# A change to a kernel

A Trainium2 kernel in raw Bass. Each change is traced through the code before it is run; then its result is given, and at the end why.

## The inputs

From the reference program:

~~~python
D_MODEL = 2048
BATCH = 1
SEQ = 256
DEPTH = 1
DEC_BATCH = 8
DEC_SEQ = 4
PAST_LEN = 2048
PAGE_SIZE = 128
D_MIX = D_MODEL
D_MLSTM = D_MIX // 2
N_HEADS = 4
HEAD_DIM = D_MLSTM // N_HEADS
D_CONV = D_MIX - D_MLSTM
CONV_WIDTH = 31
D_FF = 5632
CHUNK = 64
EPS = 1e-6
FFN_RES = 0.5
D_IN = 4 * D_MLSTM + 2 * D_CONV + 2 * N_HEADS
kernel_name = "hymba_mlstm_conformerconv_macaron_step"
_drawn_inputs = setup_inputs
def setup_inputs(seed: int = 0) -> dict:
    key = jax.random.key(seed)
    ks = iter(jax.random.split(key, 40))
    nrm = lambda shape, s: jax.random.normal(next(ks), shape, jnp.float32) * s
    gain = lambda shape: 1.0 + nrm(shape, 0.05)
    Lr = DEPTH
    b_f = jnp.broadcast_to(jnp.linspace(3.0, 6.0, N_HEADS, dtype=jnp.float32), (Lr, N_HEADS)) + nrm((Lr, N_HEADS), 0.01)
    return {
        "x_prompt": nrm((BATCH, SEQ, D_MODEL), 1.0),
        "x_sample": nrm((DEC_BATCH, DEC_SEQ, D_MODEL), 1.0),
        "state_mlstm_C": nrm((Lr, DEC_BATCH, N_HEADS, HEAD_DIM, HEAD_DIM), 0.1),
        "state_mlstm_n": nrm((Lr, DEC_BATCH, N_HEADS, HEAD_DIM), 0.1),
        "state_mlstm_m": nrm((Lr, DEC_BATCH, N_HEADS), 1.0),
        "state_conv": nrm((Lr, DEC_BATCH, CONV_WIDTH - 1, D_CONV), 0.5),
        "g_ffn1_pre": gain((Lr, D_MODEL)),
        "w_ffn1_gate": nrm((Lr, D_MODEL, D_FF), D_MODEL ** -0.5),
        "w_ffn1_up": nrm((Lr, D_MODEL, D_FF), D_MODEL ** -0.5),
        "w_ffn1_down": nrm((Lr, D_FF, D_MODEL), D_FF ** -0.5),
        "g_ffn1_post": gain((Lr, D_MODEL)),
        "g_mix_pre": gain((Lr, D_MODEL)),
        "w_in": nrm((Lr, D_MODEL, D_IN), D_MODEL ** -0.5),
        "b_igate": nrm((Lr, N_HEADS), 0.1),
        "b_fgate": b_f,
        "w_dw": nrm((Lr, CONV_WIDTH, D_CONV), CONV_WIDTH ** -0.5),
        "b_dw": nrm((Lr, D_CONV), 0.02),
        "g_conv_ln": gain((Lr, D_CONV)),
        "b_conv_ln": nrm((Lr, D_CONV), 0.02),
        "w_out": nrm((Lr, D_MIX, D_MODEL), D_MIX ** -0.5),
        "g_mix_post": gain((Lr, D_MODEL)),
        "g_ffn2_pre": gain((Lr, D_MODEL)),
        "w_ffn2_gate": nrm((Lr, D_MODEL, D_FF), D_MODEL ** -0.5),
        "w_ffn2_up": nrm((Lr, D_MODEL, D_FF), D_MODEL ** -0.5),
        "w_ffn2_down": nrm((Lr, D_FF, D_MODEL), D_FF ** -0.5),
        "g_ffn2_post": gain((Lr, D_MODEL)),
    }
def setup_inputs(seed=0):
    import zlib
    import numpy as np
    out = dict(_drawn_inputs(seed))
    spreads = {}
    factors = {'b_dw': 3.473, 'b_conv_ln': 7.614, 'g_ffn2_post': 3.455}
    for name, (base, spread) in spreads.items():
        noise = np.random.default_rng([zlib.crc32(name.encode()), seed]).standard_normal(out[name].shape)
        drawn = base * np.exp(spread * noise) if base else spread * noise
        out[name] = __import__('jax').numpy.asarray(drawn.astype(out[name].dtype))
    for name, factor in factors.items():
        out[name] = (out[name] * factor).astype(out[name].dtype)
    return out
~~~

## The kernel

This version passes the check below. Parts that the changes do not touch are left out, as marked.

~~~python
from contextlib import ExitStack
import concourse.bass as bass
import concourse.mybir as mybir
import numpy as np
F32 = mybir.dt.float32
F32R = mybir.dt.float32r
ALU = mybir.AluOpType
ACT = mybir.ActivationFunctionType
AX_X = mybir.AxisListType.X
P = 128
D_MODEL = 2048
D_FF = 5632
SEQ = 256
NB, NT = 8, 4
NS = NB * NT
TOK = SEQ + NS
H, DH = 4, 256
DC = DH // P
# ... lines 19 to 25 left out
CH = 8
# ... lines 27 to 39 left out
PIECES = FFN2_P + FFN_PIECES
# ... lines 41 to 46 left out
R_BM, R_EM, R_GK, R_WI, ROWS = 0, TOK, 2 * TOK, 3 * TOK, 3 * TOK + NS
PADT = 1 + SEQ + NB * (1 + NT)
UP_W = HIST + SEQ + NB * (HIST + NT)
NEW_C = HIST * (1 + NB)
def at(base, per, i):
    return base if i is None else i * per + base
class Chain:
    def __init__(self, eng, sem):
        self.eng, self.sem, self.base, self.k, self.i, self.per = eng, sem, 0, 0, None, 0
    def link(self, ins):
        ins.then_inc(self.sem, 1)
        self.k += 1
        self.eng.wait_ge(self.sem, at(self.base + self.k, self.per, self.i))
    def enter(self, i, per):
        self.base, self.k, self.i, self.per = self.base + self.k, 0, i, per
    def leave(self, times):
        assert self.k == self.per, (self.k, self.per)
        self.base, self.k, self.i, self.per = self.base + self.per * times, 0, None, 0
def hybrid_layer_kernel(nc, stream, x_in, vecs, gate_vec, c_in, n_in, conv_in,
                        y_out, cp_out, np_out, cs_out, ns_out, m_out, conv_out):
    with ExitStack() as ctx:
        def sb(name, shape, dt=F32):
            return ctx.enter_context(nc.sbuf_tensor(name, shape, dt))
        def sem(name):
            return ctx.enter_context(nc.semaphore(name))
# ... lines 72 to 78 left out
        ident = sb("ident", [P, P])
        rstd = sb("rstd", [P, TOK])
        rpost = sb("rpost", [P, TOK])
        ssq = sb("ssq", [P, TOK])
        sq = sb("sq", [P, 2, TOK])
        scr = sb("scr", [P, 7, TOK])
        arena = [-(-nc.sbuf_base // 32) * 32]
        pad_bytes = -(-4 * PADT // 32) * 32
        def place(name, shape, dt=F32, where=None):
            t = nc.alloc_sbuf_tensor_at(name, shape, dt, offset=where if where is not None else arena[0])
            if where is None:
                arena[0] += -(-4 * int(np.prod(shape[1:])) // 32) * 32
            return t
        xl = place("xl", [P, XC, TOK], F32R)
        mix_at = arena[0]
        hh = place("hh", [P, FF_HALVES[0], TOK], F32R)
        hl = place("hl", [P, FF_HALVES[0], TOK], F32R)
        y_at = arena[0]
        y = place("y", [P, XC, TOK])
        y_end = arena[0]
        assert arena[0] <= nc.sbuf_usable_end, arena
        arena[0] = mix_at
        mh = place("mh", [P, D_MLSTM // P, TOK], F32R)
        ml = place("ml", [P, D_MLSTM // P, TOK], F32R)
        qkvo = place("qkvo", [P, 4, DC, TOK])
        yc = place("yc", [P, CC, TOK])
        c_at = arena[0]
        C = place("C", [P, NB, DC, DH])
# ... lines 107 to 112 left out
        cpr = place("cpr", [P, DC, DH])
        rows = place("rows", [H, ROWS])
        rowc = place("rowc", [H, TOK])
        bc = place("bc", [P, ROWS])
        vtok = place("vtok", [P, 2, DH])
        ktg = place("ktg", [P, 2, DH])
# ... lines 119 to 125 stand in the diff
        newc = place("newc", [P, 2, NEW_C])
        wcur = place("wcur", [P, 2, TAPS])
        bcur = place("bcur", [P, 2])
        ysum = sq[:, 0, :]
        sel = place("sel", [H, P])
        colc = place("colc", [P, 4])
        cols = place("cols", [NS, 2])
        gkm = place("gkm", [NS, NB])
        mask = place("mask", [NS, NB])
        gv = place("gv", [H, 2 + NB])
        n0 = place("n0", [P, H, DC, NB])
# ... lines 137 to 147 stand in the diff
        landed = [sem(f"piece_landed{s}") for s in range(SLOTS)]
        x_landed = [sem(f"x_landed{c}") for c in range(4)]
        vec_landed, small_landed = sem("vec_landed"), sem("small_landed")
        hi_ready = sem("hi_ready")
        lo_ready = [sem("lo_ready_even"), sem("lo_ready_odd")]
        piece_done = sem("piece_done")
        tile_evicted = sem("tile_evicted")
        consts_ready = sem("consts_ready")
        x_hi, x_ready, x_new = sem("x_hi"), sem("x_ready"), sem("x_new")
        sq_ready, ssq_added, ssq_clear = sem("sq_ready"), sem("ssq_added"), sem("ssq_clear")
        norm_sum, norm_var, norm_sd = sem("norm_sum"), sem("norm_var"), sem("norm_sd")
        sig_ready, gated, h_f32, h_hi, h_ready = (sem("sig_ready"), sem("gated"), sem("h_f32"),
                                                  sem("h_hi"), sem("h_ready"))
        dve_chain, act_chain, pool_chain = sem("dve_chain"), sem("act_chain"), sem("pool_chain")
        pads_ready, az_ready, e_ready, e1_ready, ln_ready = (sem("pads_ready"), sem("az_ready"), sem("e_ready"),
                                                             sem("e1_ready"), sem("ln_ready"))
        args_ready, rows_ready, m_ready = sem("args_ready"), sem("rows_ready"), sem("m_ready")
        sel_ready, rowsT_done, bc_ready, col_ready = (sem("sel_ready"), sem("rowsT_done"), sem("bc_ready"),
                                                      sem("col_ready"))
        hist_landed, hist_ready, sigb_ready, u_ready = (sem("hist_landed"), sem("hist_ready"),
# ... lines 168 to 175 stand in the diff
        osig_ready, hm_ready, hm_hi, mix_ready, kg_ready, kg_read = (
            sem("osig_ready"), sem("hm_ready"), sem("hm_hi"), sem("mix_ready"), sem("kg_ready"), sem("kg_read"))
        c_landed, stored, out_stored, small_stored = (sem("c_landed"), sem("c_stored"), sem("out_stored"),
                                                      sem("small_stored"))
        ln_sum, ln_mu, ln_cent, ln_sq, ln_sqsum, ln_var, ln_sd = (
            sem("ln_sum"), sem("ln_mu"), sem("ln_cent"), sem("ln_sq"), sem("ln_sqsum"), sem("ln_var"), sem("ln_sd"))
        ln_yn, ln_z, ln_sig, ln_silu, ln_hi, conv_ready = (
            sem("ln_yn"), sem("ln_z"), sem("ln_sig"), sem("ln_silu"), sem("ln_hi"), sem("conv_ready"))
        nn_ready = sem("nn_ready")
# ... lines 185 to 188 left out
        def padded(row, k):
            if k == 0:
                return row[:, 1:1 + SEQ]
            return row[:, 1 + SEQ:PADT].rearrange("h (b t) -> h b t", b=NB)[:, :, 1:1 + NT]
        def resets(row):
            return row[:, 1 + SEQ:PADT].rearrange("h (b t) -> h b t", b=NB)[:, :, 0:1]
        def compact(row, k):
# ... lines 196 to 201 stand in the diff
            return upad[:, j, HIST + SEQ:UP_W].rearrange("p (b w) -> p b w", b=NB)[:, :, off:off + n]
        @block.sync
        def _(sp):
            sp.dma_start(vec[:, :], vecs).then_inc(vec_landed, 16)
            for c in range(0, XC, 4):
# ... lines 207 to 223 left out
        def _(pe):
# ... lines 225 to 229 left out
            def multiply(T, g, j, k, mov_hi, mov_lo, first, last):
# ... lines 231 to 235 left out
                return pe.matmul(out, wl, mov_hi[:, k, :], start=False, stop=last)
            def project(T, g, tper, gper, i, x_from=None):
                tile_start(T, tper, i)
                for n in range(XC // CH):
                    piece_start(g + n, gper, i)
                    for j in range(CH):
# ... lines 242 to 244 left out
                        last = multiply(T, g + n, j, k, xh, xl, k == 0, k == XC - 1)
                    last.then_inc(piece_done, 1)
            def column_sums(n, out, src):
                pe.matmul(out, ones[:, :], src, start=True, stop=True).then_inc(norm_sum, 1)
            def down(T, g, per_tile, tiles, n_chunks, tper, gper, i, h_from):
                for f in range(tiles * n_chunks):
# ... lines 251 to 256 left out
                    last = multiply(T + t, g + f // CH, f % CH, k, hh, hl, k == 0, k == n_chunks - 1)
                    if f % CH == CH - 1:
                        last.then_inc(piece_done, 1)
# ... lines 260 to 285 left out
            def broadcast_rows(h):
# ... lines 287 to 291 left out
                half = ROWS // 2
                pe.matmul(bank[5][:, 0:half], sel[:, :], rows[:, 0:half], start=True, stop=True).then_inc(rowsT_done, 1)
                pe.matmul(bank[6][:, 0:half], sel[:, :], rows[:, half:ROWS], start=True, stop=True).then_inc(rowsT_done, 1)
                I4 = ident[0:H, 0:H]
# ... lines 296 to 298 left out
                pe.transpose(bank[4][0:NS, 16:20], rowc[:, SEQ:TOK], I4)
                pe.transpose(bank[4][0:NS, 20:24], rows[:, R_GK + SEQ:R_GK + TOK], I4).then_inc(rowsT_done, 1)
            def to_token_major(h):
                pe.wait_ge(tile_evicted, at(HEAD_T + 8, HEAD_TILES, h))
                for j, src in enumerate((2, 1)):
                    for c in range(DC):
                        mm = pe.transpose(bank[7][0:NS, (2 * j + c) * P:(2 * j + c + 1) * P],
                                          qkvo[:, src, c, SEQ:TOK], ident[:, :])
                mm.then_inc(tr_done, 1)
                pe.wait_ge(bc_ready, at(2, 2, h))
                for b, src in ((5, 2), (6, 1)):
                    for t in range(2):
                        for c in range(DC):
                            mm = pe.transpose(bank[b][:, (2 * t + c) * P:(2 * t + c + 1) * P],
                                              qkvo[:, src, c, t * P:(t + 1) * P], ident[:, :])
                    mm.then_inc(tr_done, 1)
# ... lines 315 to 330 stand in the diff
                    out = bank[5 + b % 2]
                    for c in range(DC):
                        if b < NB:
                            mm = pe.matmul(out[:, c * DH:(c + 1) * DH], ksm[:, b, c * P:(c + 1) * P], vs[:, :],
                                           start=True, stop=True)
                        else:
                            for t in range(2):
                                mm = pe.matmul(out[:, c * DH:(c + 1) * DH], ktg[:, t, c * P:(c + 1) * P],
                                               vtok[:, t, :], start=(t == 0), stop=(t == 1))
                    mm.then_inc(cu_done, 1)
            def scores(h):
                pe.wait_ge(col_ready, at(1, 1, h))
                k, q = qkvo[:, 1, :, :], qkvo[:, 0, :, :]
                for lo, n, s, m, l in ((0, SEQ, 0, P, 0), (SEQ, P, P, P, P), (SEQ + P, NS, SEQ, NS, SEQ)):
                    for c in range(DC):
                        mm = pe.matmul(bank[4][0:m, lo:lo + n], k[:, c, s:s + m], q[:, c, l:l + n],
                                       start=(c == 0), stop=(c == DC - 1))
                mm.then_inc(sc_done, 1)
            def attend(h):
                pe.wait_ge(st_ready, at(1, 1, h))
                pe.wait_ge(qc_evicted, at(1, 1, h))
                out = bank[7]
                pe.matmul(out[:, 0:SEQ], ones[:, :], st[:, 0:SEQ], start=True, stop=False, skip_group_check=True)
                pe.matmul(out[:, P:SEQ], ones[:, :], st[:, SEQ:SEQ + P], start=False, stop=True, skip_group_check=True)
                pe.matmul(out[:, SEQ:TOK], ones[0:NS, :], st[0:NS, SEQ + P:SEQ + P + NS],
                          start=False, stop=False, skip_group_check=True)
                for c in range(DC):
                    mm = pe.matmul(out[:, SEQ:TOK], ones[:, :], qwn[:, c, :], start=False, stop=(c == DC - 1),
                                   skip_group_check=True)
                mm.then_inc(num_done, 1)
                pe.wait_ge(cu_evicted, at(NB + 1, NB + 1, h))
                for e in range(DC):
                    out = bank[5 + e]
                    pe.matmul(out[:, 0:SEQ], vtok[:, 0, e * P:(e + 1) * P], st[:, 0:SEQ], start=True, stop=False,
                              skip_group_check=True)
# ... lines 366 to 371 stand in the diff
                    project(HEAD_T + q, HEAD_P + 2 * q, HEAD_TILES, 2 * HEAD_TILES, h)
                    if q == 4:
                        broadcast_rows(h)
                    if q == 8:
# ... lines 376 to 382 left out
            def out_half(T, g, q, lo, i, conv_from=None):
                piece_start(g, 8, i)
                for j in range(CH):
                    if lo:
                        if conv_from is not None:
                            pe.wait_ge(conv_ready, conv_from + j + 1)
                        last = multiply_conv(T, g, j)
                    else:
                        last = multiply(T, g, j, j, mh, ml, j == 0, False)
                last.then_inc(piece_done, 1)
# ... lines 393 to 400 left out
            pe.wait_ge(st_ready, H)
            pe.matmul(bank[4][:, 0:TOK], ones[:, :], ysum, start=True, stop=True).then_inc(ln_sum, 1)
            pe.wait_ge(mix_ready, 2 * H)
            for q in range(4):
# ... lines 405 to 411 stand in the diff
                    mm.then_inc(ln_sqsum, 1)
            for q in range(4):
                out_half(OUT_T + q, OUT_P + 4 + q, q, True, None, 0 if q == 0 else None)
            with pe.Fori(1, XC // 4) as i:
# ... lines 416 to 426 left out
        def _(act):
            def split_hi(g, per=0, i=None):
# ... lines 429 to 433 left out
                act.activation(whi[:, g % SLOTS, :], raw[:, g % SLOTS, :], ACT.Copy).then_inc(hi_ready, 1)
            def square(src, n):
                if n >= 2:
                    act.wait_ge(ssq_added, n - 1)
                act.activation(sq[:, n % 2, :], src, ACT.Square).then_inc(sq_ready, 1)
            def norm_root(k, scale):
                act.wait_ge(norm_var, k + 1)
                act.activation(scr[:, 6, :], scr[:, 5, :], ACT.Sqrt, scale=scale).then_inc(norm_sd, 1)
            def x_operands(pre, n_new, n_sq):
                for c in range(XC):
# ... lines 444 to 447 left out
                    act.activation(xh[:, c, :], x[:, c, :], ACT.Copy, scale=gain(pre, c)).then_inc(x_hi, 1)
                    square(x[:, c, :], n_sq + c)
            def ffn(g, T, f_from, sq_from, norm_at):
                for half, n in enumerate(FF_HALVES):
                    def body(i, first):
                        for jj in range(2):
# ... lines 454 to 465 left out
                            act.activation(hh[:, jj if i is None else i * 2 + jj, :], scr[:, 4, :], ACT.Copy)\
# ... lines 467 to 475 left out
                    last = g + per * loops == PIECES
                    with act.Fori(0, loops - last) as i:
                        down_body(g, T, tiles, n, per, i, half, sq_from, 0)
                    if last:
# ... lines 480 to 482 left out
            def down_body(g, T, tiles, n, per, i, half, sq_from, d0):
                t = 0
                for p in range(per):
                    split_hi(g + p + LOOK, per, i)
                    if (p + 1) * CH >= (t + 1) * n:
                        if half == 1:
                            act.wait_ge(tile_evicted, at(T + t + 1, tiles, i))
                            act.wait_ge(ssq_added, at(sq_from + t - 1, tiles, i))
                            act.activation(sq[:, (sq_from + t) % 2, :], y[:, at(d0 + t, tiles, i), :],
# ... lines 492 to 504 left out
            act.activation(scr[0:H, 3, :], scr[0:H, 2, :], ACT.Exp, scale=-1.0).then_inc(e_ready, 1)
# ... lines 506 to 508 left out
            for k in range(2):
                act.activation(compact(rows[:, R_EM:R_EM + TOK], k), padded(mrun, k), ACT.Exp, scale=-1.0)\
                   .then_inc(rows_ready, 1)
            act.activation(rows[:, R_GK:R_GK + TOK], scr[0:H, 6, :], ACT.Exp).then_inc(rows_ready, 1)
            act.activation(rows[:, R_WI:ROWS], scr[0:H, 0, 0:NS], ACT.Exp).then_inc(rows_ready, 1)
            act.wait_ge(m_ready, 1)
            act.dma_start(m_out[:, 0:NT], mout[:, 0:NT]).then_inc(stored, 16)
            act.dma_start(m_out[:, NT:1 + NB], mout[:, NT:1 + NB]).then_inc(stored, 16)
            with act.Fori(0, H) as h:
                for q in range(HEAD_TILES):
# ... lines 519 to 526 left out
                    if q == 1:
                        act.wait_ge(hist_landed, at(16, 16, h))
                        for j in range(2):
                            act.activation(up_dec(j, HIST), hist[:, j, :].rearrange("p (b w) -> p b w", b=NB),
                                           ACT.Copy).then_inc(hist_ready, 1)
                    if q in (2, 4):
# ... lines 533 to 535 left out
                        act.activation(newc[:, j, 0:HIST], up_prompt(j, HIST, SEQ), ACT.Copy)
                        act.activation(newc[:, j, HIST:NEW_C].rearrange("p (b w) -> p b w", b=NB),
                                       up_dec(j, HIST, NT), ACT.Copy).then_inc(newc_ready, 1)
                    if q == 3:
                        act.dma_start(C[:, :, :, :], c_in[h]).then_inc(c_landed, 16)
                    if q == 4:
                        act.wait_ge(newc_ready, at(2, 2, h))
                        act.dma_start(conv_out[h], newc[:, :, :]).then_inc(stored, 16)
                        for k in range(2):
                            act.wait_ge(rowsT_done, at(k + 1, 3, h))
                            half = ROWS // 2
                            act.activation(bc[:, k * half:(k + 1) * half], bank[5 + k][:, 0:half], ACT.Copy)\
                               .then_inc(bc_ready, 1)
                    if q == 5:
                        act.wait_ge(bc_ready, at(2, 2, h))
                        act.wait_ge(col_ready, at(1, 1, h))
                        act.activation(wt[:, 0:SEQ], bc[:, R_BM:R_BM + SEQ], ACT.Exp, bias=colc[:, 0:1])
# ... lines 553 to 563 stand in the diff
                        act.wait_ge(cu_evicted, at(NB + 1, NB + 1, h))
                        act.dma_start(cs_out[h], C[:, :, :, :]).then_inc(stored, 16)
                        act.dma_start(cp_out[h], cpr[:, :, :]).then_inc(stored, 16)
            split_hi(OUT_P + 3)
            for c in range(CC):
# ... lines 569 to 573 left out
            for c in range(CC):
# ... lines 575 to 577 left out
                act.activation(sg8[:, c, :], yc[:, c, :], ACT.Sigmoid, scale=vec[:, V_GLN + c:V_GLN + c + 1],
                               bias=vec[:, V_BLN + c:V_BLN + c + 1]).then_inc(ln_sig, 1)
            for c in range(CC):
                act.wait_ge(ln_silu, c + 1)
                act.activation(xh[:, c, :], yc[:, c, :], ACT.Copy).then_inc(ln_hi, 1)
            for p in range(5, 7):
                split_hi(OUT_P + p)
            def out_body(i, i0):
                for p in range(8):
                    if i is not None or p >= 4:
                        split_hi(OUT_P + p + LOOK + 8 * i0, 8, i)
                    if p >= 4:
# ... lines 590 to 593 left out
                        act.activation(sq[:, n % 2, :], y[:, at(t + 4 * i0, 4, i), :], ACT.Square).then_inc(sq_ready, 1)
# ... lines 595 to 602 left out
        def _(dve):
            chain = Chain(dve, dve_chain)
            link = chain.link
# ... lines 606 to 611 left out
            def norm_factor(k, out):
                dve.wait_ge(norm_sum, k + 1)
                dve.tensor_scalar(scr[:, 5, :], bank[4][:, 0:TOK], 1.0 / D_MODEL, EPS, ALU.mult, ALU.add)\
                   .then_inc(norm_var, 1)
                dve.wait_ge(norm_sd, k + 1)
                link(dve.reciprocal(out[:, :], scr[:, 6, :]))
            def x_lo(pre, c, n_x):
                dve.wait_ge(x_hi, n_x + c + 1)
                dve.scalar_tensor_tensor(out=xl[:, c, :], in0=x[:, c, :], scalar=gain(pre, c),
                                         in1=xh[:, c, :].bitcast(F32), op0=ALU.mult, op1=ALU.subtract)\
                   .then_inc(x_ready, 1)
            def residual(post, pre, n_x, n_new):
                for c in range(XC + 1):
                    if c < XC:
                        link(dve.tensor_tensor(scr[:, c % 2, :], y[:, c, :], rpost[:, :], ALU.mult))
                        dve.scalar_tensor_tensor(out=x[:, c, :], in0=scr[:, c % 2, :], scalar=gain(post, c),
                                                 in1=x[:, c, :], op0=ALU.mult, op1=ALU.add).then_inc(x_new, 1)
                    if c and pre:
                        x_lo(pre, c - 1, n_x)
            def evict_scaled(T, tper, i, out, k=None):
                src = bank[T % 4][:, 0:TOK]
                if k is None:
                    ins = dve.tensor_tensor(out, src, rstd[:, :], ALU.mult)
                else:
                    ins = dve.scalar_tensor_tensor(out=out, in0=src, scalar=k, in1=rstd[:, :], op0=ALU.mult,
                                                   op1=ALU.mult)
                ins.then_inc(tile_evicted, 1)
                dve.wait_ge(tile_evicted, at(T + 1, tper, i))
            def ffn(g, T, f_from, norm_at):
                for half, n in enumerate(FF_HALVES):
                    def body(i, first):
                        for jj in range(2):
# ... lines 644 to 653 left out
                            dve.tensor_tensor(scr[:, 4, :], scr[:, 5 + jj, :], scr[:, 3, :], ALU.mult).then_inc(h_f32, 1)
# ... lines 655 to 674 left out
            def down_body(g, T, tiles, n, per, i, half, d0):
                t = 0
                for p in range(per):
                    split_lo(g + p + LOOK, per, i)
                    if (p + 1) * CH >= (t + 1) * n:
# ... lines 680 to 684 left out
                        else:
                            ins = dve.tensor_tensor(out, src, out, ALU.add)
# ... lines 687 to 694 left out
            norm_factor(1, rpost)
# ... lines 696 to 701 left out
            dve.tensor_tensor(g_in, gates[0:H, 0:TOK], rstd[0:H, :], ALU.mult)
            dve.tensor_tensor(g_f, gates[32:32 + H, 0:TOK], rstd[32:32 + H, :], ALU.mult).then_inc(tile_evicted, 1)
# ... lines 704 to 706 left out
            dve.tensor_scalar(g_in, g_in, gv[:, 0:1], None, ALU.add)
            link(dve.tensor_scalar(g_f, g_f, gv[:, 1:2], None, ALU.add))
            dve.scalar_tensor_tensor(out=g_az, in0=g_f, scalar=-1.0, in1=g_f, op0=ALU.mult, op1=ALU.max)\
               .then_inc(az_ready, 1)
            dve.wait_ge(e_ready, 1)
            dve.tensor_scalar(g_e, g_e, 1.0, None, ALU.add).then_inc(e1_ready, 1)
# ... lines 713 to 716 left out
            link(dve.scalar_tensor_tensor(out=g_lf, in0=g_f, scalar=0.0, in1=g_ln, op0=ALU.min, op1=ALU.subtract))
            for k in range(2):
                dve.tensor_copy(padded(lfb, k), compact(g_lf, k))
                last = dve.tensor_copy(padded(lfm, k), compact(g_lf, k))
            link(last)
            dve.tensor_tensor_scan(bsum[:, :], one[:, :], lfb[:, :], 0.0, ALU.mult, ALU.add)
            link(dve.tensor_tensor_scan(mrun[:, :], lfm[:, :], igp[:, :], 0.0, ALU.add, ALU.max))
            for k in range(2):
                dve.tensor_tensor(compact(rows[:, R_BM:R_BM + TOK], k), padded(bsum, k), padded(mrun, k), ALU.subtract)
                last = dve.tensor_tensor(compact(rowc[:, :], k), padded(igp, k), padded(bsum, k), ALU.subtract)
            link(last)
            dve.tensor_scalar(g_arg[:, 0:SEQ], rowc[:, 0:SEQ], rows[:, SEQ - 1:SEQ], None, ALU.add)
            bm_dec = compact(rows[:, R_BM:R_BM + TOK], 1)
            dve.tensor_tensor(compact(g_arg, 1), compact(rowc[:, :], 1),
                              bm_dec[:, :, NT - 1:NT].broadcast_to([H, NB, NT]), ALU.add)
            m0 = gv[:, 2:2 + NB].rearrange("h (b t) -> h b t", t=1)
            dve.tensor_tensor(g_in[:, 0:NS].rearrange("h (b t) -> h b t", b=NB), bm_dec,
                              m0.broadcast_to([H, NB, NT]), ALU.add).then_inc(args_ready, 1)
            dve.tensor_copy(mout[:, 0:1], mrun[:, SEQ:SEQ + 1])
            dve.tensor_copy(mout[:, 1:1 + NB].rearrange("h (b t) -> h b t", t=1),
                            padded(mrun, 1)[:, :, NT - 1:NT]).then_inc(m_ready, 1)
            def conv_taps(j, a, b):
                acc_p = scr[:, 3, 0:SEQ]
                acc_d = scr[:, 3, SEQ:TOK].rearrange("p (b t) -> p b t", b=NB)
                for k in range(a, b):
                    w = wcur[:, j, k:k + 1]
                    if k == 0:
                        dve.tensor_scalar(acc_p, up_prompt(j, SEQ), w, bcur[:, j:j + 1], ALU.mult, ALU.add)
                        ins = dve.tensor_scalar(acc_d, up_dec(j, NT), w, bcur[:, j:j + 1], ALU.mult, ALU.add)
                    else:
                        dve.scalar_tensor_tensor(out=acc_p, in0=up_prompt(j, SEQ, k), scalar=w, in1=acc_p,
                                                 op0=ALU.mult, op1=ALU.add)
# ... lines 749 to 755 stand in the diff
                for q in range(HEAD_TILES):
                    split_lo(HEAD_P + 2 * q + 4, 2 * HEAD_TILES, h)
                    dve.wait_ge(piece_done, at(HEAD_P + 2 * q + 2, 2 * HEAD_TILES, h))
                    T = HEAD_T + q
                    if q == 0:
# ... lines 761 to 764 left out
                        dve.tensor_scalar(sel[:, :], ones[0:H, :], ident[0:H, bass.ds(h, 1)], None,
                                          ALU.mult).then_inc(sel_ready, 1)
# ... lines 767 to 776 left out
                    elif q in (4, 5):
                        evict_scaled(T, HEAD_TILES, h, k_[:, q - 4, :], DH ** -0.5)
                        conv_taps(0, 16 + 8 * (q - 4), min(24 + 8 * (q - 4), TAPS))
                        if q == 4:
                            dve.wait_ge(rowsT_done, at(3, 3, h))
                            dve.tensor_copy(colc[:, :].rearrange("p (k o) -> p k o", o=1),
                                            bank[4][:, 0:4 * H].rearrange("p (k h) -> p k h", h=H)[:, :, bass.ds(h, 1)])
                            dve.tensor_copy(cols[:, :].rearrange("p (k o) -> p k o", o=1),
# ... lines 785 to 791 stand in the diff
                    elif q in (6, 7):
                        evict_scaled(T, HEAD_TILES, h, v_[:, q - 6, :])
                        dve.wait_ge(u_ready, at(2, 2, h))
                        conv_taps(1, 8 * (q - 6), 8 * (q - 5))
# ... lines 796 to 833 stand in the diff
                            if b < NB:
                                Cb = C[:, b, :, :].rearrange("p c e -> p (c e)")
                                g_st = bc[:, R_WI + b * NT + NT - 1:R_WI + (b + 1) * NT]
                                dve.scalar_tensor_tensor(out=Cb, in0=Cb, scalar=g_st, in1=src, op0=ALU.mult,
                                                         op1=ALU.add).then_inc(cu_evicted, 1)
# ... lines 839 to 845 left out
                        dve.tensor_tensor(st[:, 0:n], bank[4][:, 0:n], wt[:, 0:n], ALU.mult)
                        dve.tensor_tensor(st[0:NS, n:n + NS], bank[4][0:NS, n:n + NS], wt[0:NS, n:n + NS],
                                          ALU.mult).then_inc(st_ready, 1)
# ... lines 849 to 851 left out
                    else:
                        evict_scaled(T, HEAD_TILES, h, scr[:, 1, :])
                        dve.wait_ge(kg_ready, at(1, 1, h))
                        dve.tensor_reduce(nnp[:, bass.ds(h, 1), :].rearrange("p o c -> p (o c)"),
                                          scr[:, 5:7, 0:SEQ], AX_X, ALU.add)
                        link(dve.tensor_reduce(nred[:, :, :].rearrange("p c b -> p (c b)"),
                                               scr[:, 5:7, SEQ:TOK].rearrange("p c (b t) -> p c b t", b=NB), AX_X,
# ... lines 859 to 886 stand in the diff
                                              mh[:, h * DC + e, :].bitcast(F32), ALU.subtract).then_inc(mix_ready, 1)
            chain.leave(H)
            dve.wait_ge(ln_sum, 1)
            link(dve.tensor_scalar(scr[:, 0, :], bank[4][:, 0:TOK], 1.0 / D_CONV, None, ALU.mult))
# ... lines 891 to 893 left out
            dve.tensor_scalar(scr[:, 5, :], bank[5][:, 0:TOK], 1.0 / D_CONV, EPS, ALU.mult, ALU.add)\
               .then_inc(ln_var, 1)
            dve.wait_ge(ln_sd, 1)
            link(dve.reciprocal(scr[:, 1, :], scr[:, 6, :]))
            for c in range(CC):
                dve.tensor_tensor(yc[:, c, :], yc[:, c, :], scr[:, 1, :], ALU.mult).then_inc(ln_yn, 1)
                dve.wait_ge(ln_yn, c + 1)
                dve.tensor_scalar(sq8[:, c, :], yc[:, c, :], vec[:, V_GLN + c:V_GLN + c + 1],
                                  vec[:, V_BLN + c:V_BLN + c + 1], ALU.mult, ALU.add).then_inc(ln_z, 1)
# ... lines 903 to 920 left out
            norm_factor(3, rpost)
# ... lines 922 to 924 left out
            norm_factor(5, rpost)
            residual("g_ffn2_post", None, 0, 2 * XC)
        @block.gpsimd
        def _(pool):
# ... lines 929 to 939 left out
            def add_sq(n, per=0, i=None):
                pool.wait_ge(sq_ready, at(n + 1, per, i))
                pool.tensor_tensor(ssq[:, :], ssq[:, :], sq[:, n % 2, :], ALU.add).then_inc(ssq_added, 1)
                pool.wait_ge(ssq_added, at(n + 1, per, i))
            def ffn(g, T, f_from, sq_from, norm_at):
                for half, n in enumerate(FF_HALVES):
                    with pool.Fori(0, n // 2) as i:
                        for jj in range(2):
# ... lines 948 to 950 left out
                            pool.tensor_tensor(scr[:, 5 + jj, :], scr[:, jj, :], scr[:, 2, :], ALU.mult).then_inc(gated, 1)
# ... lines 952 to 971 left out
            pool.memset(ident[:, :], 0.0).then_inc(pool_chain, 1)
            pool.memset(ones[:, :], 1.0)
            pool.wait_ge(pool_chain, 1)
            pool.affine_select(out=ident[:, :], in_=ident[:, :], compare_op=ALU.not_equal, fill=1.0, base=0,
# ... lines 976 to 988 left out
            pool.memset(mask[:, :], 1.0)
# ... lines 990 to 995 left out
            pool.affine_select(out=mask[:, :], in_=mask[:, :], compare_op=ALU.is_ge, fill=0.0, base=0,
                               pattern=[[-NT, NB]], channel_multiplier=1).then_inc(pool_chain, 1)
            pool.wait_ge(pool_chain, 2)
            pool.affine_select(out=mask[:, :], in_=mask[:, :], compare_op=ALU.is_ge, fill=0.0, base=NT - 1,
                               pattern=[[NT, NB]], channel_multiplier=-1).then_inc(pads_ready, 1)
# ... lines 1001 to 1006 stand in the diff
                for q in range(HEAD_TILES):
                    split_lo(HEAD_P + 2 * q + 3, 2 * HEAD_TILES, h)
                    if q in (1, 3):
                        j = q // 2
                        pool.wait_ge(sigb_ready, at(j + 1, 2, h))
                        pool.wait_ge(hist_ready, at(2, 2, h))
                        pool.tensor_tensor(up_prompt(j, SEQ, HIST), scr[:, 0, 0:SEQ], scr[:, 2, 0:SEQ], ALU.mult)
                        pool.tensor_tensor(up_dec(j, NT, HIST),
                                           scr[:, 0, SEQ:TOK].rearrange("p (b t) -> p b t", b=NB),
                                           scr[:, 2, SEQ:TOK].rearrange("p (b t) -> p b t", b=NB), ALU.mult)\
                            .then_inc(u_ready, 1)
                    if q == 6:
# ... lines 1019 to 1021 left out
                        pool.tensor_tensor(scr[:, 5, :], qkvo[:, 1, 0, :], bc[:, R_GK:R_GK + TOK], ALU.mult)
# ... lines 1023 to 1025 left out
                        dec = wt[0:NS, SEQ + P:SEQ + P + NS].rearrange("p (b t) -> p b t", b=NB)
                        pool.affine_select(out=dec, in_=dec, compare_op=ALU.is_ge, fill=0.0, base=0,
                                           pattern=[[NT, NB], [1, NT]], channel_multiplier=-1).then_inc(pool_chain, 1)
                        pool.wait_ge(pool_chain, at(3, 1, h))
                        pool.tensor_tensor(scr[:, 6, :], qkvo[:, 1, 1, :], bc[:, R_GK:R_GK + TOK], ALU.mult)\
                            .then_inc(kg_ready, 1)
                        pool.affine_select(out=dec, in_=dec, compare_op=ALU.is_ge, fill=0.0, base=0,
                                           pattern=[[-NT, NB], [0, NT]], channel_multiplier=1).then_inc(w_ready, 1)
                    if q in (6, 10):
                        j = 0 if q == 6 else 1
                        pool.wait_ge(conv_done, at(j + 1, 2, h))
                        pool.tensor_tensor(ysum, ysum, yc[:, h * 2 + j, :], ALU.add).then_inc(ysum_added, 1)
# ... lines 1038 to 1044 stand in the diff
            pool.wait_ge(nn_ready, H)
            pool.dma_start(ns_out, nns[:, :, :, :]).then_inc(small_stored, 16)
            pool.dma_start(np_out, nnp[:, :, :]).then_inc(small_stored, 16)
            split_lo(OUT_P + 3)
            for c in range(CC):
                pool.wait_ge(ln_sig, c + 1)
                pool.wait_ge(ln_z, c + 1)
                pool.tensor_tensor(yc[:, c, :], sq8[:, c, :], sg8[:, c, :], ALU.mult).then_inc(ln_silu, 1)
# ... lines 1053 to 1082 left out
def kernel(**inputs):
# ... lines 1084 to 1093 left out
    for h in range(H):
        for c in range(2):
            tiles += [a0 + 2 * h + c, b0 + 2 * h + c]
        for base in (k0, v0, q0, o0):
            tiles += [base + DC * h, base + DC * h + 1]
# ... lines 1099 to 1106 left out
    assert len(stream) == PIECES
# ... lines 1108 to 1112 left out
    x_in = np.concatenate([_feature_major(a["x_prompt"][0]), _feature_major(a["x_sample"].reshape(NS, D_MODEL))], axis=2)
    gate_vec = np.concatenate([a["b_igate"].T, a["b_fgate"].T, a["state_mlstm_m"][0].T], axis=1)
    c_in = a["state_mlstm_C"][0].reshape(NB, H, DC, P, DH).transpose(1, 3, 0, 2, 4)
    n_in = a["state_mlstm_n"][0].reshape(NB, H, DC, P).transpose(3, 1, 2, 0)
# ... lines 1117 to 1138 left out
~~~

## The check

Each version is built for the chip and then run in the instruction-level simulator with its race detector on. The run must end, and the outputs must be finite and agree with the reference within bounds. A version can fail by a data race, a semaphore race, a deadlock, NaN or inf, wrong values, a read of memory that it has not written, or a refusal by the build. The simulator fills memory that was never written with NaN and refuses most reads of bytes that still belong to an earlier tile.

## Change 1, to the kernel above

~~~diff
--- before.py
+++ after.py
@@ -119,7 +119,6 @@
         vs = place("vs", [NS, DH])
         ksm = place("ksm", [NS, NB, DH])
         wt = place("wt", [P, SEQ + P + NS])
-        ks = place("ks", [NS, DH], F32, arena[0])
         st = place("st", [P, SEQ + P + NS])
         upad = place("upad", [P, 2, UP_W])
         hist = place("hist", [P, 2, NB * HIST])
@@ -137,11 +136,11 @@
         nns = place("nns", [P, H, DC, NB])
         nnp = place("nnp", [P, H, DC])
         nred = place("nred", [P, DC, NB])
-        qw = place("qw", [P, DC, NS])
         qwn = place("qwn", [P, DC, NS])
-        qcs = place("qcs", [P, DC, NS])
+        qct = place("qct", [NS, DH])
         mout = place("mout", [H, 1 + NB])
         assert arena[0] <= nc.sbuf_usable_end, (arena, nc.sbuf_usable_end)
+        print('FREE', nc.sbuf_usable_end-arena[0])
         sq8 = qkvo[:, :, :, :].rearrange("p a b t -> p (a b) t")
         sg8 = C[:, :, :, :].rearrange("p b c e -> p (b c e)")[:, 0:CC * TOK].rearrange("p (c t) -> p c t", c=CC)
         bank = [ctx.enter_context(nc.psum_tensor(f"bank{i}", [P, 512], F32)) for i in range(8)]
@@ -168,8 +167,8 @@
                                                         sem("sigb_ready"), sem("u_ready"))
         newc_ready, conv_done, ysum_added = sem("newc_ready"), sem("conv_done"), sem("ysum_added")
         w_exp, w_ready = sem("w_exp"), sem("w_ready")
-        tr_done, tr_evicted, ksm_ready, qw_ready = (sem("tr_done"), sem("tr_evicted"), sem("ksm_ready"),
-                                                    sem("qw_ready"))
+        tr_done, tr_evicted, gkm_ready, qw_ready, den_ready = (
+            sem("tr_done"), sem("tr_evicted"), sem("gkm_ready"), sem("qw_ready"), sem("den_ready"))
         qc_done, qc_evicted, cu_done, cu_evicted = (sem("qc_done"), sem("qc_evicted"), sem("cu_done"),
                                                     sem("cu_evicted"))
         sc_done, st_ready, num_done, hm_num = sem("sc_done"), sem("st_ready"), sem("num_done"), sem("hm_num")
@@ -196,6 +195,9 @@
             if k == 0:
                 return row[:, 0:SEQ]
             return row[:, SEQ:TOK].rearrange("h (b t) -> h b t", b=NB)
+        assert NB * (NS + NT) <= TOK and DC == 2
+        qm = (sq[:, 1, 0:NB * (NS + NT)], rpost[:, 0:NB * (NS + NT)])
+        qw = [q.rearrange("p (b w) -> p b w", b=NB)[:, :, 0:NT] for q in qm]
         def up_prompt(j, n, off=0):
             return upad[:, j, off:off + n]
         def up_dec(j, n, off=0):
@@ -315,16 +317,13 @@
             def query_memory(h):
                 pe.wait_ge(c_landed, at(16, 16, h))
                 pe.wait_ge(qw_ready, at(1, 1, h))
-                pe.wait_ge(tr_evicted, at(3, 3, h))
-                for e in range(DC):
-                    for b in range(NB):
-                        for c in range(DC):
-                            mm = pe.matmul(bank[7][:, e * NS + b * NT:e * NS + (b + 1) * NT],
-                                           C[:, b, c, e * P:(e + 1) * P], qw[:, c, b * NT:(b + 1) * NT],
-                                           start=(c == 0), stop=(c == DC - 1))
+                pe.wait_ge(tr_evicted, at(2, 2, h))
+                for b in range(NB):
+                    for c in range(DC):
+                        mm = pe.matmul(bank[7][0:NS, 0:DH], qm[c][:, b * NS:(b + 1) * NS], C[:, b, c, :],
+                                       start=(b + c == 0), stop=(b + c == NB + DC - 2))
                 mm.then_inc(qc_done, 1)
             def update_memory(h):
-                pe.wait_ge(ksm_ready, at(1, 1, h))
                 for b in range(NB + 1):
                     if b >= 2:
                         pe.wait_ge(cu_evicted, at(b - 1, NB + 1, h))
@@ -366,6 +365,8 @@
                     pe.matmul(out[:, P:SEQ], vtok[:, 1, e * P:(e + 1) * P], st[:, SEQ:SEQ + P], start=False,
                               stop=True, skip_group_check=True)
                     pe.matmul(out[:, SEQ:TOK], vs[:, e * P:(e + 1) * P], st[0:NS, SEQ + P:SEQ + P + NS],
+                              start=False, stop=False, skip_group_check=True)
+                    pe.matmul(out[:, SEQ:TOK], qct[:, e * P:(e + 1) * P], ident[0:NS, 0:NS],
                               start=False, stop=True, skip_group_check=True).then_inc(num_done, 1)
             with pe.Fori(0, H) as h:
                 for q in range(HEAD_TILES):
@@ -405,7 +406,7 @@
                 tile_start(OUT_T + q, 0, None)
                 out_half(OUT_T + q, OUT_P + q, q, False, None)
                 if q == 0:
-                    pe.wait_ge(hm_num, 3 * H)
+                    pe.wait_ge(hm_num, 2 * H)
                     for c in range(CC):
                         pe.wait_ge(ln_sq, c + 1)
                         mm = pe.matmul(bank[5][:, 0:TOK], ones[:, :], sq8[:, c, :], start=(c == 0), stop=(c == CC - 1))
@@ -553,11 +554,31 @@
                         act.activation(wt[:, SEQ:SEQ + P], bc[:, R_BM + P:R_BM + SEQ], ACT.Exp, bias=colc[:, 1:2])
                         act.activation(wt[0:NS, SEQ + P:SEQ + P + NS], bc[0:NS, R_BM + SEQ:R_BM + TOK], ACT.Exp,
                                        bias=cols[:, 0:1]).then_inc(w_exp, 1)
+                    if q == 8:
+                        act.wait_ge(tr_done, at(1, 3, h))
+                        act.activation(vs[:, :], bank[7][0:NS, 0:DH], ACT.Copy)
+                        act.wait_ge(gkm_ready, at(1, 1, h))
+                        for b in range(NB):
+                            last = act.activation(ksm[:, b, :], bank[7][0:NS, DH:2 * DH], ACT.Copy,
+                                                  scale=gkm[:, b:b + 1])
+                        last.then_inc(tr_evicted, 1)
+                    if q == 9:
+                        act.wait_ge(tr_done, at(3, 3, h))
+                        act.activation(vtok[:, :, :].rearrange("p t e -> p (t e)"), bank[5][:, :], ACT.Copy)
+                        for t in range(2):
+                            last = act.activation(ktg[:, t, :], bank[6][:, t * DH:(t + 1) * DH], ACT.Copy,
+                                                  scale=colc[:, 2 + t:3 + t])
+                        last.then_inc(tr_evicted, 1)
                     if q in (10, 11):
                         o = q - 10
                         act.wait_ge(tile_evicted, at(HEAD_T + q + 1, HEAD_TILES, h))
                         act.activation(qkvo[:, 3, o, :], scr[:, o, :], ACT.Sigmoid).then_inc(osig_ready, 1)
+                    if q == 10:
+                        act.wait_ge(qc_done, at(1, 1, h))
+                        act.activation(qct[:, :], bank[7][0:NS, 0:DH], ACT.Copy).then_inc(qc_evicted, 1)
                     if q == 11:
+                        act.wait_ge(num_done, at(1, 3, h))
+                        act.activation(scr[:, 2, :], bank[7][:, 0:TOK], ACT.Abs).then_inc(den_ready, 1)
                         for e in range(DC):
                             act.wait_ge(hm_ready, at(e + 1, 2, h))
                             act.activation(mh[:, h * DC + e, :], scr[:, 4 + e, :], ACT.Copy).then_inc(hm_hi, 1)
@@ -749,7 +770,7 @@
                         ins = dve.scalar_tensor_tensor(out=acc_d, in0=up_dec(j, NT, k), scalar=w, in1=acc_d,
                                                        op0=ALU.mult, op1=ALU.add)
                     link(ins)
-            HEAD_LINKS = 72
+            HEAD_LINKS = 67
             with dve.Fori(0, H) as h:
                 chain.enter(h, HEAD_LINKS)
                 k_, v_ = qkvo[:, 1, :, :], qkvo[:, 2, :, :]
@@ -785,7 +806,8 @@
                                             bank[4][0:NS, 4 * H:6 * H].rearrange("p (k h) -> p k h", h=H)
                                             [:, :, bass.ds(h, 1)]).then_inc(col_ready, 1)
                             dve.wait_ge(col_ready, at(1, 1, h))
-                            dve.tensor_scalar(gkm[:, :], mask[:, :], cols[:, 1:2], None, ALU.mult)
+                            dve.tensor_scalar(gkm[:, :], mask[:, :], cols[:, 1:2], None, ALU.mult)\
+                                .then_inc(gkm_ready, 1)
                         else:
                             dve.tensor_copy(yc[:, h * 2, :], scr[:, 3, :]).then_inc(conv_done, 1)
                             dve.wait_ge(conv_done, at(1, 2, h))
@@ -796,38 +818,24 @@
                     elif q in (8, 9):
                         evict_scaled(T, HEAD_TILES, h, qkvo[:, 0, q - 8, :])
                         if q == 8:
-                            dve.wait_ge(tr_done, at(1, 3, h))
-                            dve.tensor_copy(vs[:, :], bank[7][0:NS, 0:DH])
-                            dve.tensor_copy(ks[:, :], bank[7][0:NS, DH:2 * DH]).then_inc(tr_evicted, 1)
-                            dve.wait_ge(tr_done, at(2, 3, h))
-                            dve.tensor_copy(vtok[:, :, :].rearrange("p t e -> p (t e)"), bank[5][:, :])\
-                               .then_inc(tr_evicted, 1)
-                            dve.wait_ge(tr_done, at(3, 3, h))
-                            dve.tensor_scalar(ktg[:, 0, :], bank[6][:, 0:DH], colc[:, 2:3], None, ALU.mult)
-                            dve.tensor_scalar(ktg[:, 1, :], bank[6][:, DH:2 * DH], colc[:, 3:4], None, ALU.mult)\
-                               .then_inc(tr_evicted, 1)
-                            dve.wait_ge(tr_evicted, at(3, 3, h))
-                            for b in range(NB):
-                                last = dve.tensor_scalar(ksm[:, b, :], ks[:, :], gkm[:, b:b + 1], None, ALU.mult)
-                            last.then_inc(ksm_ready, 1)
                             conv_taps(1, 16, 20)
                         else:
                             dve.wait_ge(bc_ready, at(2, 2, h))
-                            wi = bc[:, R_WI:ROWS].rearrange("p (o t) -> p o t", o=1).broadcast_to([P, DC, NS])
-                            link(dve.tensor_tensor(qw[:, :, :], qkvo[:, 0, :, SEQ:TOK], wi, ALU.mult))
+                            wi = bc[:, R_WI:ROWS].rearrange("p (b t) -> p b t", b=NB)
+                            for c in range(DC):
+                                last = dve.tensor_tensor(
+                                    qw[c], qkvo[:, 0, c, SEQ:TOK].rearrange("p (b t) -> p b t", b=NB), wi, ALU.mult)
+                            link(last)
                             for c in range(DC):
                                 last = dve.tensor_tensor(
                                     qwn[:, c, :].rearrange("p (b t) -> p b t", b=NB),
-                                    qw[:, c, :].rearrange("p (b t) -> p b t", b=NB),
+                                    qw[c],
                                     n0[:, bass.ds(h, 1), c, :].rearrange("p o b -> p b o").broadcast_to([P, NB, NT]),
                                     ALU.mult)
                             last.then_inc(qw_ready, 1)
                             conv_taps(1, 20, 26)
                     elif q == 10:
                         evict_scaled(T, HEAD_TILES, h, scr[:, 0, :])
-                        dve.wait_ge(qc_done, at(1, 1, h))
-                        dve.tensor_copy(qcs[:, :, :].rearrange("p c t -> p (c t)"), bank[7][:, 0:DC * NS])\
-                           .then_inc(qc_evicted, 1)
                         for b in range(NB + 1):
                             dve.wait_ge(cu_done, at(b + 1, NB + 1, h))
                             src = bank[5 + b % 2][:, :]
@@ -859,28 +867,21 @@
                                                ALU.add))
                         g_st = bc[:, R_WI:ROWS].rearrange("p (b t) -> p b t", b=NB)[:, :, NT - 1:NT]
                         for c in range(DC):
-                            last = dve.tensor_tensor(scr[:, 2, c * NB:(c + 1) * NB],
+                            last = dve.tensor_tensor(scr[:, 3, c * NB:(c + 1) * NB],
                                                      n0[:, bass.ds(h, 1), c, :].rearrange("p o b -> p (o b)"),
                                                      g_st.rearrange("p b t -> p (b t)"), ALU.mult)
                         link(last)
                         dve.tensor_tensor(nns[:, bass.ds(h, 1), :, :].rearrange("p o c b -> p (o c b)"),
-                                          scr[:, 2, 0:DC * NB], nred[:, :, :].rearrange("p c b -> p (c b)"), ALU.add)\
+                                          scr[:, 3, 0:DC * NB], nred[:, :, :].rearrange("p c b -> p (c b)"), ALU.add)\
                            .then_inc(nn_ready, 1)
                         dve.wait_ge(nn_ready, at(1, 1, h))
-                        dve.wait_ge(num_done, at(1, 3, h))
-                        link(dve.tensor_copy(scr[:, 2, :], bank[7][:, 0:TOK]))
-                        link(dve.scalar_tensor_tensor(out=scr[:, 2, :], in0=scr[:, 2, :], scalar=-1.0,
-                                                      in1=scr[:, 2, :], op0=ALU.mult, op1=ALU.max))
+                        dve.wait_ge(den_ready, at(1, 1, h))
                         link(dve.tensor_tensor(scr[:, 2, :], scr[:, 2, :], bc[:, R_EM:R_EM + TOK], ALU.max))
-                        dve.reciprocal(scr[:, 2, :], scr[:, 2, :]).then_inc(hm_num, 1)
+                        link(dve.reciprocal(scr[:, 2, :], scr[:, 2, :]))
                         for e in range(DC):
                             dve.wait_ge(num_done, at(e + 2, 3, h))
-                            dve.wait_ge(hm_num, at(e + 1, 3, h))
-                            link(dve.tensor_copy(scr[:, 4 + e, :], bank[5 + e][:, 0:TOK]))
-                            link(dve.tensor_tensor(scr[:, 4 + e, SEQ:TOK], scr[:, 4 + e, SEQ:TOK], qcs[:, e, :],
-                                                   ALU.add))
-                            dve.tensor_tensor(scr[:, 4 + e, :], scr[:, 4 + e, :], scr[:, 2, :], ALU.mult)\
-                               .then_inc(hm_num, 1)
+                            dve.tensor_tensor(scr[:, 4 + e, :], bank[5 + e][:, 0:TOK], scr[:, 2, :], ALU.mult)\
+                                .then_inc(hm_num, 1)
                         for e in range(DC):
                             dve.wait_ge(hm_hi, at(e + 1, 2, h))
                             dve.tensor_tensor(ml[:, h * DC + e, :], scr[:, 4 + e, :],
@@ -1001,6 +1002,8 @@
             for c in range(XC):
                 add_sq(2 * XC + c)
             pool.memset(ysum, 0.0)
+            for q in qm:
+                pool.memset(q, 0.0)
             split_lo(GATE_P + 3)
             clear_ssq(3)
             with pool.Fori(0, H) as h:
@@ -1038,7 +1041,7 @@
                         pool.wait_ge(ysum_added, at(j + 1, 2, h))
                     if q == 11:
                         for e in range(DC):
-                            pool.wait_ge(hm_num, at(e + 2, 3, h))
+                            pool.wait_ge(hm_num, at(e + 1, 2, h))
                             pool.wait_ge(osig_ready, at(e + 1, 2, h))
                             pool.tensor_tensor(scr[:, 4 + e, :], scr[:, 4 + e, :], qkvo[:, 3, e, :], ALU.mult)\
                                 .then_inc(hm_ready, 1)
~~~

### Trace

1. The hunks in order.
 - `ks` (placed over `st`), `qw` and `qcs` go. `qct` [32, 256] arrives, and a `print` is added.
 - `ksm_ready` becomes `gkm_ready`, and `den_ready` is new.
 - `qm` is a pair of views on `sq[:, 1, :]` and `rpost`; `qw[c]` is a strided view of each.
 - `query_memory` becomes 16 matmuls into `bank[7][0:NS, 0:DH]`, waiting `tr_evicted` 2 per head. `update_memory` loses `ksm_ready`.
 - `attend` gains a matmul of `qct` with `ident` per `e`. PE's wait on `hm_num` becomes `2 * H`.
 - ScalarE takes the evictions of banks 7, 5 and 6, the `qct` copy and an Abs of bank 7.
 - VectorE: `HEAD_LINKS` 67, `gkm_ready`, evictions removed, `qw[c]` written, scratch moved to `scr[:, 3]`, the tail shortened.
 - GpSimd: memsets of `qm`, and `hm_num` at `e + 1` of 2.

2. Space and shapes. `qw` and `qcs` cost 256 bytes each per partition and `qct` costs 1024, so growth is 512 bytes; `ks` was an alias and frees nothing. The total needs left-out lines, so no sum can be formed. The assert gives 8·(32+4) = 288 ≤ TOK = 288, and DC is 256/128 = 2.

3. Does the padded view yield a block layout? `qw[c]` writes column 36b + t with t in 0..3, and the matmul reads 32b..32b+31, so the query sits at 4b + t within block b. For b = 0 that is 0..3, for b = 3 it is 12..15, for b = 7 it is 28..31. A neighbour lands at 4b + 36 or beyond (b+1), or at 4b − 33 or below (b−1), which is −5 at b = 7. Each block therefore holds only its own four tokens, and the other columns must be zero. `start` holds only at b = c = 0; `stop` needs b + c = 8, which is only (7, 1). The result is [token, e] summed over c, the same contraction as before.

4. Who zeroes `qm`, and is that ordered? `pool.memset(q, 0.0)` follows `add_sq(2 * XC + c)`, whose last n is 47, slot 1, and which waits on its own `ssq_added`. ScalarE's square 47 is complete through `sq_ready`. For `rpost`, VectorE's reads in `residual` are linked before `x_new`. The lines in which ScalarE waits on `x_new` are left out; it squares the new `x`, and `sq_ready` for c = 15 then follows all sixteen reads. Between there and the heads no norm write to `rpost` is printed: k = 1 comes before, k = 3 and k = 5 after.
 The memsets carry no increment. Does VectorE's q == 9 write follow them? VectorE waits `u_ready` at q == 6, from a later Pool instruction. The Trainium skill page on GPSIMD says completion needs every core, and each core takes instructions in turn, so the later completion covers the memsets. Closed. VectorE rewrites only the same four columns per block in each head, so the zeros survive.

5. `attend`. The added matmul has lhsT [32, 128] and moving ident [32, 32], giving out[e, t] = qct[t, e]. In bank 5+e the first matmul has start=True, so the Trainium skill's PSUM page has the whole bank's bits cleared on those quadrants. Columns SEQ:TOK are then overwritten by the `vs` matmul and added to by `qct`. This replaces the addition of `qcs`. `qct` is ready because `attend` waits `qc_evicted`.

6. Bank 7. The transposes write v at 0:256 and k at 256:512, then `tr_done` 1; ScalarE reads both and increments `tr_evicted`. `query_memory` waits for 2, so bank 7 and banks 5 and 6 are all read, and `vs`, `ksm`, `vtok`, `ktg` are written, because ScalarE increments in order. Then `qc_done`, the `qct` copy, `qc_evicted`, `attend` into bank 7, `num_done` 1, Abs. The next head's transposes must follow the Abs: `den_ready` reaches VectorE, which only later raises the `tile_evicted` that `to_token_major` awaits. Closed.

7. Removed waits. `update_memory` no longer waits `ksm_ready`, and VectorE at q == 10 no longer waits `qc_done` before writing C. Both hold only if the query precedes the update on PE. The calls are left out, but the old code settles it: VectorE waited `qc_done` before any `cu_done`, while update b ≥ 2 waits `cu_evicted` from that VectorE code. An update placed first would have hung the passing kernel. The Trainium skill has matmuls complete in program order, so `cu_done` 1 covers all query reads of C and `qm`. Closed.

8. ScalarE deadlock. At q == 8 it waits `tr_done` 1 (PE after project 8, needing the q = 7 eviction) and `gkm_ready` (VectorE q == 4). At q == 9 it waits `tr_done` 3, which needs its own `bc_ready` from q == 4. At q == 10 it waits the q = 10 eviction, then `qc_done`, which needs `qw_ready` from VectorE q == 9 and `tr_evicted` 2 already given. After the loop it splits `OUT_P + 3`, so it runs through piece 2q+4 at q; VectorE's split of 2q+4 needs no later trip. At q == 11 the Abs waits `num_done` 1, needing `st_ready`, `qc_evicted` and `cu_evicted`, all from q == 10 code. No cycle appears.

9. `scr[:, 2]`. Earlier use is the conv gate, read by Pool before `u_ready`, which VectorE waits on before the evictions ScalarE awaits. VectorE's n0 product used slot 2 and would now collide with the Abs, but it moved to `scr[:, 3]`. The taps run to 31 with q == 9 ending at 26; the remaining taps and the copy to `yc` are unprinted, but Pool awaits that copy's `conv_done` in each head and VectorE's printed q == 11 branch does not hold the copy, so VectorE issues it before the q == 11 branch. In-place max and reciprocal are linked. The next head's gate write follows ScalarE's wait on `hm_ready` 2, hence both reads of slot 2.

10. Counts. Links lost: copy, negate-max, and two per `e` (4), six in all; gained: reciprocal, one. 72 − 5 = 67. `hm_num` is now 2 per head; Pool waits e+1 of 2, PE 2·4. An unprinted waiter on `hm_num` cannot be excluded.

11. Legality. ScalarE Copy with a [P, 1] scale is already used through `gain`. VectorE's tail multiply takes one PSUM input. The Trainium skill lists abs in every table set. `colc` is ready, since ScalarE awaited `col_ready` at q == 5. Next-head writes of `gkm` and `colc` follow ScalarE's reads through `tr_evicted`, PE and VectorE.

12. No fault is found in the printed lines. The riskiest new access is the query read of zero-padded `sq` and `rpost` beside VectorE's update of C; it closes by `dve.wait_ge(cu_done, at(b + 1, NB + 1, h))` and PE program order. The forecast is a pass, with the space assert and left-out waiters as residual risk.

Verdict before the run: it passes the check (chance of passing: 83 in 100).

### Result

The version passed the check.

## Why change 1 passed

A near version failed with a data race:

~~~text
RaceCondition: Single-core race (core 0)
WRITE(scr) without proper synchronization with prior op WRITE(scr) which is Activation instruction #504, but this WRITE is only synchronized with Activation instructions through #502.
Prior Instruction I-5630 : ACT Activation wait:S[num_done]>=R[Activation_tmp_5509] out=[dt.float32@scr_set+576:[[2016, 128], [1, 288]]] in=[dt.float32@bank7_set:[[512, 128], [1, 288]], 0, 1, 0] func=ActivationFunctionType.Abs  update:S[den_ready]++1
[cut]
~~~

From that version to this one:

~~~diff
--- before.py
+++ after.py
@@ -868,10 +868,10 @@
                         g_st = bc[:, R_WI:ROWS].rearrange("p (b t) -> p b t", b=NB)[:, :, NT - 1:NT]
                         for c in range(DC):
-                            last = dve.tensor_tensor(scr[:, 2, c * NB:(c + 1) * NB],
+                            last = dve.tensor_tensor(scr[:, 3, c * NB:(c + 1) * NB],
                                                      n0[:, bass.ds(h, 1), c, :].rearrange("p o b -> p (o b)"),
                                                      g_st.rearrange("p b t -> p (b t)"), ALU.mult)
                         link(last)
                         dve.tensor_tensor(nns[:, bass.ds(h, 1), :, :].rearrange("p o c b -> p (o c b)"),
-                                          scr[:, 2, 0:DC * NB], nred[:, :, :].rearrange("p c b -> p (c b)"), ALU.add)\
+                                          scr[:, 3, 0:DC * NB], nred[:, :, :].rearrange("p c b -> p (c b)"), ALU.add)\
                            .then_inc(nn_ready, 1)
                         dve.wait_ge(nn_ready, at(1, 1, h))
~~~

The easiest place to break was slot 2 of `scr`. The change makes ScalarE write it at q == 11: `act.activation(scr[:, 2, :], bank[7][:, 0:TOK], ACT.Abs)`, held by `num_done` 1 and, earlier in ScalarE's own order, by the `tile_evicted` wait for the q == 11 eviction. `num_done` 1 needs `st_ready`, which VectorE raises at q == 10, so the Abs may run at any point of VectorE's q == 11 branch after `evict_scaled` and up to `dve.wait_ge(den_ready, at(1, 1, h))`.

In the near version VectorE still put the `n0` product into `scr[:, 2, c * NB:(c + 1) * NB]`, ahead of that wait. The message names the Abs as the prior write, at offset 576 = 2·288, which is slot 2. The printed part gives no id for the later write, but this product is the only write to `scr` that the repair changes, so it is the product. Two engines then write the same 16 columns with nothing ordering them.

The passing version uses `scr[:, 3, ...]`. Slot 3 is VectorE's own convolution accumulator, so the product stays on one engine, and in that branch VectorE first touches slot 2 after `den_ready`. The old kernel was protected because VectorE itself copied `bank[7]` into slot 2, after the product and after its own waits, `link(last)` and the one on `nn_ready`.

The rule comes from the message: a write needs synchronization with another engine's earlier write to the same bytes. The near version was not run on a chip.

The trace in hindsight. Step 9 decided it: slot 2 "would now collide with the Abs, but it moved to `scr[:, 3]`" is exactly the near version's fault.

One detail in step 8 holds only indirectly: `num_done` 1 "needing `st_ready`, `qc_evicted` and `cu_evicted`". In `attend` the first `num_done` increment precedes `pe.wait_ge(cu_evicted, at(NB + 1, NB + 1, h))`, so `attend` itself waits only on the first two before it. The `cu_evicted` values are still needed, because VectorE raises `st_ready` after its `cu_evicted` loop at q == 10. The absence of a cycle is unaffected.

Steps 4, 8 and 9 rested partly on left-out lines: the `x_new` wait, the split order and call places, the last taps. The build settles the space assert and the 67 links, and the run in the simulator settles any unseen `hm_num` waiter. The passing version has no second fault named.

To carry over. When work that fills a shared scratch slot moves to another engine, check every remaining use of that slot by the old engine that stands before its wait on the new semaphore; its own waits on its earlier work no longer order them against the moved work.
